# Prompt attention restructured into a burst pipeline that runs across unit boundaries, with copy pacing and sample-phase KV slots adjusted

A Trainium2 kernel in Tile, reviewed for correctness before it was run.

## The reference

~~~python
import jax, jax.numpy as jnp
from jax import lax
import numpy as np
D_MODEL = 1024
BATCH = 1
SEQ = 1024
DEPTH = 1
DEC_BATCH = 8
DEC_SEQ = 8
PAST_LEN = 4096
PAGE_SIZE = 128
CONV_CH = D_MODEL
CONV_WIDTH = 31
N_SLOTS = 8
HEAD_DIM = 64
GROUPS = ((128, 1), (512, 4), (2048, 16))
N_GROUPS = len(GROUPS)
ATT_W = N_SLOTS * HEAD_DIM
QKV_W = N_GROUPS * ATT_W
Q_BLK = 128
ALPHA = (2.0 * DEPTH) ** 0.25
BETA = (8.0 * DEPTH) ** -0.25
LN_EPS = 1e-5
SPLITS = (CONV_CH, CONV_CH, CONV_CH, QKV_W, QKV_W, QKV_W, ATT_W, D_MODEL, D_MODEL)
IN_W = sum(SPLITS)
kernel_name = "gated_conformer_dilated_alibi_deepnorm_step"
def layer_norm(x, g, b):
    xf = x.astype(jnp.float32)
    mu = xf.mean(-1, keepdims=True)
    var = jnp.square(xf - mu).mean(-1, keepdims=True)
    y = (xf - mu) * lax.rsqrt(var + LN_EPS) * g.astype(jnp.float32) + b.astype(jnp.float32)
    return y.astype(x.dtype)
def alibi_slopes():
    return 2.0 ** (-8.0 * jnp.arange(1, N_SLOTS + 1, dtype=jnp.float32) / N_SLOTS)
def in_projection(x, w_in, b_in):
    h = jnp.einsum('bsd,de->bse', x, w_in) + b_in
    offs = np.cumsum(SPLITS)[:-1].tolist()
    a_val, a_gate, z_a, q, k, v, z_b, g_a, g_b = jnp.split(h, offs, axis=-1)
    u = a_val * jax.nn.sigmoid(a_gate)
    B, S = x.shape[0], x.shape[1]
    shp = (B, S, N_GROUPS, N_SLOTS, HEAD_DIM)
    q = q.reshape(shp) * (HEAD_DIM ** -0.5)
    return u, z_a, q, k.reshape(shp), v.reshape(shp), z_b, g_a, g_b
def depthwise_valid(u_hist, conv_w):
    return lax.conv_general_dilated(u_hist, conv_w[:, None, :], window_strides=(1,), padding='VALID',
                                    dimension_numbers=('NWC', 'WIO', 'NWC'), feature_group_count=CONV_CH)
def dilated_prompt(q, k, v, window, dil, slopes):
    B, S, H, Dh = q.shape
    steps = window // dil
    span = dil * Q_BLK
    s_pad = -(-S // span) * span
    nb = s_pad // span
    pad = ((0, 0), (0, s_pad - S), (0, 0), (0, 0))
    blk = lambda t: jnp.pad(t, pad).reshape(B, nb, Q_BLK, dil, H, Dh)
    qb, kb, vb = blk(q), blk(k), blk(v)
    def with_prev(t):
        prev = jnp.pad(t[:, :-1], ((0, 0), (1, 0), (0, 0), (0, 0), (0, 0), (0, 0)))
        return jnp.concatenate([prev, t], axis=2)
    kk, vv = with_prev(kb), with_prev(vb)
    s = jnp.einsum('bnirhd,bnjrhd->bnrhij', qb, kk, preferred_element_type=jnp.float32)
    i = jnp.arange(Q_BLK)[:, None]
    j = jnp.arange(2 * Q_BLK)[None, :]
    delta = i + Q_BLK - j
    n = jnp.arange(nb)[:, None, None]
    valid = (delta >= 0) & (delta <= steps) & ((n > 0) | (j >= Q_BLK))
    bias = -slopes[:, None, None] * (delta * dil).astype(jnp.float32)
    s = jnp.where(valid[None, :, None, None], s + bias, -jnp.inf)
    lse = jax.nn.logsumexp(s, axis=-1)
    p = jnp.exp(s - lse[..., None]).astype(v.dtype)
    o = jnp.einsum('bnrhij,bnjrhd->bnirhd', p, vv)
    o = o.reshape(B, s_pad, H, Dh)[:, :S]
    lse = lse.transpose(0, 1, 4, 2, 3).reshape(B, s_pad, H)[:, :S]
    return o, lse
def dilated_sample(q, kv_buf, k, v, window, dil, slopes):
    T = q.shape[1]
    wb = kv_buf.shape[1]
    steps = window // dil
    kcat = jnp.concatenate([kv_buf[:, :, 0], k], axis=1)
    vcat = jnp.concatenate([kv_buf[:, :, 1], v], axis=1)
    jstep = jnp.arange(steps + 1)
    idx = wb + jnp.arange(T)[:, None] - jstep[None, :] * dil
    valid = idx >= 0
    idxc = jnp.maximum(idx, 0)
    kg = kcat[:, idxc]
    vg = vcat[:, idxc]
    s = jnp.einsum('bthd,btkhd->bhtk', q, kg, preferred_element_type=jnp.float32)
    s = s - slopes[:, None, None] * (jstep * dil).astype(jnp.float32)[None, None, :]
    s = jnp.where(valid, s, -jnp.inf)
    lse = jax.nn.logsumexp(s, axis=-1)
    p = jnp.exp(s - lse[..., None]).astype(v.dtype)
    o = jnp.einsum('bhtk,btkhd->bthd', p, vg)
    new_buf = jnp.stack([kcat, vcat], axis=2)[:, -wb:]
    return o, lse.transpose(0, 2, 1), new_buf
def combine_groups(outs, lses):
    o = jnp.stack(outs, axis=2)
    w = jax.nn.softmax(jnp.stack(lses, axis=2), axis=2)
    o = jnp.sum(w[..., None].astype(o.dtype) * o, axis=2)
    return o.reshape(o.shape[0], o.shape[1], ATT_W)
def merge_and_norm(x, conv_raw, attn, z_a, z_b, g_a, g_b, conv_b, conv_ln_g, conv_ln_b,
                   w_a, w_b, w_out, ln_g, ln_b):
    c = jax.nn.silu(layer_norm(conv_raw + conv_b, conv_ln_g, conv_ln_b))
    pa = jnp.einsum('bsc,cd->bsd', c * jax.nn.silu(z_a), w_a)
    pb = jnp.einsum('bsc,cd->bsd', attn * jax.nn.silu(z_b), w_b)
    m = jax.nn.sigmoid(g_a) * pa + jax.nn.sigmoid(g_b) * pb
    o = jnp.einsum('bsd,de->bse', m, w_out)
    return layer_norm(ALPHA * x + o, ln_g, ln_b)
def setup_inputs(seed: int = 0) -> dict:
    key = jax.random.key(seed)
    ks = jax.random.split(key, 20)
    f32 = jnp.float32
    nrm = lambda k, shp: jax.random.normal(k, shp, f32)
    x_prompt = nrm(ks[0], (BATCH, SEQ, D_MODEL))
    x_sample = nrm(ks[1], (DEC_BATCH, DEC_SEQ, D_MODEL))
    caches = []
    for g, (win, dil) in enumerate(GROUPS):
        wb = min(win, PAST_LEN)
        caches.append(nrm(ks[2 + g], (DEC_BATCH, wb, 2, N_SLOTS, HEAD_DIM)))
    state_conv = 0.5 * nrm(ks[5], (DEC_BATCH, CONV_WIDTH - 1, CONV_CH))
    col_scale = np.ones((IN_W,), np.float32)
    v_start = 3 * CONV_CH + 2 * QKV_W
    col_scale[v_start:v_start + QKV_W] = BETA
    w_in = nrm(ks[6], (D_MODEL, IN_W)) * (D_MODEL ** -0.5) * jnp.asarray(col_scale)
    b_in = 0.01 * nrm(ks[7], (IN_W,))
    conv_w = nrm(ks[8], (CONV_WIDTH, CONV_CH)) * (CONV_WIDTH ** -0.5)
    conv_b = 0.01 * nrm(ks[9], (CONV_CH,))
    conv_ln_g = 1.0 + 0.01 * nrm(ks[10], (CONV_CH,))
    conv_ln_b = 0.01 * nrm(ks[11], (CONV_CH,))
    w_a = nrm(ks[12], (CONV_CH, D_MODEL)) * (CONV_CH ** -0.5) * BETA
    w_b = nrm(ks[13], (ATT_W, D_MODEL)) * (ATT_W ** -0.5) * BETA
    w_out = nrm(ks[14], (D_MODEL, D_MODEL)) * (D_MODEL ** -0.5) * BETA
    ln_g = 1.0 + 0.01 * nrm(ks[15], (D_MODEL,))
    ln_b = 0.01 * nrm(ks[16], (D_MODEL,))
    return {'x_prompt': x_prompt, 'x_sample': x_sample,
            'cache_kv_w128': caches[0], 'cache_kv_w512': caches[1], 'cache_kv_w2048': caches[2],
            'state_conv': state_conv,
            'w_in': w_in, 'b_in': b_in, 'conv_w': conv_w, 'conv_b': conv_b,
            'conv_ln_g': conv_ln_g, 'conv_ln_b': conv_ln_b,
            'w_a': w_a, 'w_b': w_b, 'w_out': w_out, 'ln_g': ln_g, 'ln_b': ln_b}
def reference(x_prompt, x_sample, cache_kv_w128, cache_kv_w512, cache_kv_w2048, state_conv,
              w_in, b_in, conv_w, conv_b, conv_ln_g, conv_ln_b, w_a, w_b, w_out, ln_g, ln_b):
    slopes = alibi_slopes()
    assert DEPTH == 1
    y_p, y_s = x_prompt, x_sample
    for _layer in range(DEPTH):
        S = y_p.shape[1]
        u, z_a, q, k, v, z_b, g_a, g_b = in_projection(y_p, w_in, b_in)
        u_hist = jnp.pad(u, ((0, 0), (CONV_WIDTH - 1, 0), (0, 0)))
        conv_raw = depthwise_valid(u_hist, conv_w)
        conv_p = u_hist[:, -(CONV_WIDTH - 1):]
        outs, lses, kv_p = [], [], []
        for g, (win, dil) in enumerate(GROUPS):
            o, l = dilated_prompt(q[:, :, g], k[:, :, g], v[:, :, g], win, dil, slopes)
            outs.append(o)
            lses.append(l)
            keep = min(win, S)
            kv_p.append(jnp.stack([k[:, S - keep:, g], v[:, S - keep:, g]], axis=2))
        attn = combine_groups(outs, lses)
        y_p = merge_and_norm(y_p, conv_raw, attn, z_a, z_b, g_a, g_b, conv_b, conv_ln_g, conv_ln_b,
                             w_a, w_b, w_out, ln_g, ln_b)
        u, z_a, q, k, v, z_b, g_a, g_b = in_projection(y_s, w_in, b_in)
        u_hist = jnp.concatenate([state_conv.astype(u.dtype), u], axis=1)
        conv_raw = depthwise_valid(u_hist, conv_w)
        conv_s = u_hist[:, -(CONV_WIDTH - 1):]
        bufs = (cache_kv_w128, cache_kv_w512, cache_kv_w2048)
        outs, lses, kv_s = [], [], []
        for g, (win, dil) in enumerate(GROUPS):
            o, l, nb_ = dilated_sample(q[:, :, g], bufs[g].astype(k.dtype), k[:, :, g], v[:, :, g], win, dil, slopes)
            outs.append(o)
            lses.append(l)
            kv_s.append(nb_)
        attn = combine_groups(outs, lses)
        y_s = merge_and_norm(y_s, conv_raw, attn, z_a, z_b, g_a, g_b, conv_b, conv_ln_g, conv_ln_b,
                             w_a, w_b, w_out, ln_g, ln_b)
    return (y_p, y_s, kv_p[0], kv_p[1], kv_p[2], conv_p, kv_s[0], kv_s[1], kv_s[2], conv_s)
_first_inputs = setup_inputs
def setup_inputs(seed=0):
    import zlib
    import numpy as np
    out = dict(_first_inputs(seed))
    spreads = {}
    factors = {'b_in': 4.627,
     'conv_b': 8.0,
     'conv_ln_g': 8.0,
     'conv_ln_b': 8.0,
     'w_b': 2.926,
     'ln_g': 5.698,
     'ln_b': 5.715}
    for name, (base, spread) in spreads.items():
        noise = np.random.default_rng([zlib.crc32(name.encode()), seed]).standard_normal(out[name].shape)
        drawn = base * np.exp(spread * noise) if base else spread * noise
        out[name] = __import__('jax').numpy.asarray(drawn.astype(out[name].dtype))
    for name, factor in factors.items():
        out[name] = (out[name] * factor).astype(out[name].dtype)
    return out
_narrow_inputs = setup_inputs
def setup_inputs(seed=0):
    out = dict(_narrow_inputs(seed))
    wider = {'conv_ln_g': 12.0, 'conv_ln_b': 12.0, 'ln_g': 6.41, 'ln_b': 6.41}
    for name, times in wider.items():
        mean = out[name].mean()
        out[name] = (mean + times * (out[name] - mean)).astype(out[name].dtype)
    return out
_drawn_inputs = setup_inputs
def setup_inputs(seed=0):
    import zlib
    import numpy as np
    out = dict(_drawn_inputs(seed))
    spreads = {}
    factors = {}
    for name, (base, spread) in spreads.items():
        noise = np.random.default_rng([zlib.crc32(name.encode()), seed]).standard_normal(out[name].shape)
        drawn = base * np.exp(spread * noise) if base else spread * noise
        out[name] = __import__('jax').numpy.asarray(drawn.astype(out[name].dtype))
    for name, factor in factors.items():
        out[name] = (out[name] * factor).astype(out[name].dtype)
    return out
~~~

## The kernel before

This version passed the check below.

Parts that the change does not touch are left out, as marked.

~~~python
from contextlib import ExitStack
import numpy as np
import concourse.bass as bass
from concourse import mybir
from concourse._compat import with_exitstack
F32 = mybir.dt.float32
F32R = mybir.dt.float32r
AF = mybir.ActivationFunctionType
ALU = mybir.AluOpType
AX = mybir.AxisListType
PSUM = bass.MemoryType.PSUM
DRAM = bass.MemoryType.DRAM
P = 128
D = 1024
KT = D // P
NP_ = 1024
NS = 64
NT = NP_ + NS
CHUNKS = ((0, 384), (384, 352), (736, 352))
GROUPS = ((128, 1), (512, 4), (2048, 16))
ALPHA = 2.0 ** 0.25
EPS = 1e-5
NEG = -1e30
F_AVAL, F_AGATE, F_ZA, F_Q, F_K, F_V, F_ZB, F_GA, F_GB = 0, 8, 16, 24, 36, 48, 60, 64, 72
TCKW = {"schedule_with_timeline_sim": True}
HP = 1500
LP = -800
BURSTS = (((0, 1), (2, 3), (4, 5), (6, 7)), ((0, 1, 2, 3), (4, 5), (6, 7)), ((0, 1, 2, 3), (4, 5, 6, 7)))
SYNC = mybir.DependencyInfo(mybir.DependencyClass.Sync, mybir.DependencyReason.DATA)
V_SLOTS = (14, 15, 16, 17, 19, 21, 22, 23)
B_CONV = (2, 4, 6, 8, 11)
W_CONV = ((5,), (6,), (7,), ())
@with_exitstack
def trunk_kernel(ctx, tc, I, O):
    nc = tc.nc
    sync, act, dve, pool, pe = nc.sync, nc.scalar, nc.vector, nc.gpsimd, nc.tensor
    const = ctx.enter_context(tc.tile_pool(name="const", bufs=1))
    xs = ctx.enter_context(tc.tile_pool(name="xs", bufs=1))
    wp = ctx.enter_context(tc.tile_pool(name="wp", bufs=2))
    sp = ctx.enter_context(tc.tile_pool(name="sp", bufs=1))
    hp = ctx.enter_context(tc.tile_pool(name="hp", bufs=1))
    tiny = ctx.enter_context(tc.tile_pool(name="tiny", bufs=2))
    psm = ctx.enter_context(tc.tile_pool(name="psm", bufs=1, space=PSUM))
    dram = ctx.enter_context(tc.tile_pool(name="dram", bufs=1, space=DRAM))
# ... lines 45 to 48 left out
    def slot(i, shape, dt=F32, n="s"):
        return sp.tile(shape, dt, tag=f"S{i}", name=nm(n))
    def xslot(i, shape, dt=F32R, n="x"):
        return xs.tile(shape, dt, tag=f"X{i}", name=nm(n))
    def half(tag, shape, bufs, dt=F32):
        return hp.tile(shape, dt, tag=tag, bufs=bufs, name=nm(tag))
    def mm_ps():
        return psm.tile([P, 512], F32, tag="mm", bufs=3, name=nm("mm"))
    def s_ps():
        return psm.tile([P, 2, 512], F32, tag="S", bufs=1, name=nm("S"))
    def pt_ps():
        return psm.tile([P, 512], F32, tag="PT", bufs=2, name=nm("PT"))
    def o_ps():
        return psm.tile([P, 512], F32, tag="O", bufs=1, name=nm("O"))
    raw_first = wp.tile([P, D], F32, tag="raw", name=nm("raw"))
# ... lines 64 to 69 left out
    raw_second = wp.tile([P, D], F32, tag="raw", name=nm("raw"))
# ... lines 71 to 75 left out
    xlo = [xslot(8 + k, [P, NT]) for k in range(KT)]
    def split(dst_hi, dst_lo, src):
        h = act.activation(out=dst_hi, in_=src, func=AF.Copy)
        dve.tensor_tensor(out=dst_lo, in0=src, in1=dst_hi.bitcast(F32), op=ALU.subtract)
        return h
    def cload(name, shape):
        t = const.tile(shape, F32, name=nm(name))
        sync.dma_start(out=t, in_=I[name])
        return t
    def load_w(src, n, raw=None, parts=1):
        if raw is None:
            raw = wp.tile([P, D], F32, tag="raw", name=nm("raw"))
            sync.dma_start(out=raw[:, :n], in_=src)
        hi = wp.tile([P, D], F32R, tag="hi", name=nm("hi"))
        lo = wp.tile([P, D], F32R, tag="lo", name=nm("lo"))
# ... lines 91 to 96 left out
    for g, step in ((2, 255), (1, 252), (0, 120)):
        W = GROUPS[g][0]
# ... lines 99 to 101 left out
    credit = [0.0, 0.0]
    def pace(ins):
        credit[0] += credit[1]
        while credit[0] >= 1.0 and copies:
            credit[0] -= 1.0
            dst, src = copies.pop(0)
            with tc.issue_after(ins.ins):
                act.dma_start(out=dst, in_=src)
    w0 = load_w(None, D, raw_first, parts=4)
    for ci, (c0, cn) in enumerate(CHUNKS):
        if ci == 1:
            w1 = load_w(None, D, raw_second)
        for k in range(KT):
            split(xhi[k][:, c0:c0 + cn], xlo[k][:, c0:c0 + cn], xraw[k][:, c0:c0 + cn])
    b_sb = cload("b_in", [P, 80])
    ident = cload("ident", [P, P])
    sel = cload("sel", [P, 32])
    hmask = cload("hmask", [P, 8])
# ... lines 120 to 123 left out
    ones = const.tile([P, P], F32, name="ones")
    pool.memset(ones, 1.0 / D)
    eps = const.tile([P, 1], F32, name="eps")
    pool.memset(eps, EPS)
    bq8 = const.tile([P, 12], F32, name="bq8")
    dve.tensor_scalar(out=bq8, in0=b_sb[:, F_Q:F_Q + 12], scalar1=0.125, scalar2=None, op0=ALU.mult)
    def proj_chunk(parts, c0, cn):
        ps = mm_ps()
        ops = []
        for hi, lo, xh, xl in parts:
            for k in range(len(xh)):
                w = slice(k * P, (k + 1) * P)
                x = slice(c0, c0 + cn)
                ops += [(hi[:, w], xh[k][:, x]), (hi[:, w], xl[k][:, x]), (lo[:, w], xh[k][:, x])]
        for i, (a, b) in enumerate(ops):
            pe.matmul(ps[:, :cn], a, b, start=(i == 0), stop=(i == len(ops) - 1))
        return ps[:, :cn]
    def proj(parts, evac):
        for ci, (c0, cn) in enumerate(CHUNKS):
            evac(ci, c0, cn, proj_chunk(parts, c0, cn))
    def in_proj(f, evac, w=None):
        hi, lo = w or load_w(I["w_in"][f], D)
        proj([(hi, lo, xhi, xlo)], evac)
    def to_tile(dst, f, d, q=False):
        bias = bq8[:, f - F_Q:f - F_Q + 1] if q else b_sb[:, f:f + 1]
        def ev(ci, c0, cn, ps):
            n = min(cn, NP_ - c0)
            parts = [(dst[:, :NP_].rearrange("p (r i) -> p r i", r=d)[:, :, c0 // d:(c0 + n) // d],
                      ps[:, :n].rearrange("p (i r) -> p r i", r=d))]
            if d == 1:
                parts = [(dst[:, c0:c0 + cn], ps)]
            elif n < cn:
                parts.append((dst[:, NP_:], ps[:, n:]))
            for o, i in parts:
                act.activation(out=o, in_=i, func=AF.Identity, bias=bias, scale=0.125 if q else 1.0)
        return ev
    attn = [None] * 4
    keep = [slot(18, [P, NT], n="keep"), None, slot(20, [P, NT], n="keep")]
    qs = keep[0][:, :12 * NS].rearrange("p (g n) -> p g n", g=12)
    vn = [keep[2][:96, 512 * w:512 * w + 512] for w in range(2)]
# ... lines 164 to 166 left out
    def rotate(key, slots):
        i = rot.get(key, 0)
        rot[key] = i + 1
        return slots[i % len(slots)]
    def qtiles(g):
        out = []
        for t in range(8):
            if g == 0:
                q = slice(t * P, (t + 1) * P)
                k = slice(max(t - 1, 0) * P, (t + 1) * P)
                out.append((q, k, 2 if t else 1, [t - 1, t] if t else [t]))
            elif g == 1:
                n, r = divmod(t, 4)
                q = slice(256 * r + P * n, 256 * r + P * (n + 1))
                k = slice(256 * r, 256 * r + P * (n + 1))
                out.append((q, k, 1 + n, [r, 4 + r] if n else [r]))
            else:
                q = slice(t * P, (t + 1) * P)
                out.append((q, q, 1, [t]))
        return out
    vd = dram.tile([3, NP_, 512], F32, name="vd")
    XP = None
    def project_v(g):
        nonlocal XP
        if XP is None:
            XP = slot(10, [P, KT, 2, NS], F32R, n="xp")
            for k in range(KT):
                pool.tensor_copy(out=XP[:, k, 0], in_=xhi[k][:, NP_:])
                pool.tensor_copy(out=XP[:, k, 1], in_=xlo[k][:, NP_:])
        wh, wl = [], []
        for i in range(4):
            raw = wp.tile([P, D], F32, tag="raw", name=nm("raw"))
            sync.dma_start(out=raw, in_=I["w_v"][g, :, i * D:(i + 1) * D])
            hi = slot(V_SLOTS[2 * i], [P, 2, 512], F32R, n="vhi")
            lo = slot(V_SLOTS[2 * i + 1], [P, 2, 512], F32R, n="vlo")
            with tc.high_priority(HP):
                s = split(hi.rearrange("p a b -> p (a b)"), lo.rearrange("p a b -> p (a b)"), raw)
                pace(s)
            wh += [hi[:, j] for j in range(2)]
            wl += [lo[:, j] for j in range(2)]
        vb = slot(11, [P, 512], n="vb")
        sync.dma_start(out=vb, in_=I["b_v"][g:g + 1].to_broadcast([P, 512]))
        n0 = NP_ - min(GROUPS[g][0], NP_)
        for t in range(9):
            ps = mm_ps()
            st = slot(rotate("vst", (12, 13)), [P, 512], n="vst")
            if t < 8:
                c = slice(t * P, (t + 1) * P)
                ops = []
                for k in range(KT):
                    ops += [(xhi[k][:, c], wh[k]), (xhi[k][:, c], wl[k]), (xlo[k][:, c], wh[k])]
                for i, (a, b) in enumerate(ops):
                    pe.matmul(ps, a, b, start=(i == 0), stop=(i == len(ops) - 1))
                dve.tensor_tensor(out=st, in0=ps, in1=vb, op=ALU.add)
                pool.dma_start(out=vd[g, c], in_=st)
                if t * P >= n0:
                    pool.dma_start(out=O[f"vt{g}"][t * P - n0:(t + 1) * P - n0], in_=st)
            else:
                ops = [(XP[:, k].rearrange("p a n -> p (a n)"), w[k]) for k in range(KT) for w in (wh, wl)]
                for i, (a, b) in enumerate(ops):
                    pe.matmul(ps, a, b, start=(i == 0), stop=(i == len(ops) - 1))
                act.activation(out=st[:NS], in_=ps[NS:], func=AF.Copy)
                dve.tensor_tensor(out=st[:NS], in0=ps[:NS], in1=st[:NS], op=ALU.add)
                dve.tensor_tensor(out=st[:NS], in0=st[:NS], in1=vb[:NS], op=ALU.add)
                for w in range(2):
                    pool.tensor_copy(out=vn[w][32 * g:32 * g + 32], in_=st[32 * w:32 * w + 32])
                pool.dma_start(out=O[f"vt{g}"][NP_ - n0:], in_=st[:NS])
    def load_v(f, g):
        vt = slot(rotate("vt", (6, 7)), [P, 8, P], n="vt")
        src = vd[g, :, f * P:(f + 1) * P]
        if g == 0:
            sync.dma_start(out=vt, in_=src.rearrange("(t p) x -> p t x", p=P))
        elif g == 1:
            for n in range(2):
                sync.dma_start(out=vt[:, 4 * n:4 * n + 4],
                               in_=src[512 * n:512 * n + 512].rearrange("(i r) x -> i r x", r=4))
        else:
            d = src.rearrange("(i t b) x -> b i t x", t=8, b=2)
            for b in range(2):
                sync.dma_start(out=vt[64 * b:64 * b + 64], in_=d[b])
        return vt
    def prompt_attention(f, g, q, k, vt, scr):
        bias = half("bias", [P, 2, 256], 1)
        sync.dma_start(out=bias, in_=I["pbias"][g, f])
        st = tiny.tile([P, 8, 2, 2], F32, tag="st", bufs=4, name=nm("st"))
        og = slot(rotate("O", (8, 9, 10, 11)), [P, NP_], n="og")
        tiles = qtiles(g)
        last = None
        def scores(burst):
            nonlocal last
            off, n = {}, 0
            for t in burst:
                off[t] = n
                n += tiles[t][2] * P
            ps = s_ps()
            for t in burst:
                qc, kc, nb, _ = tiles[t]
                for h in range(2):
                    hs = slice(64 * h, 64 * h + 64)
                    with tc.high_priority(100):
                        m = pe.matmul(ps[:, h, off[t]:off[t] + nb * P], q[hs, qc], k[hs, kc], start=True, stop=True)
                    if last is not None:
                        tc.add_manual_dep(m.ins, last.ins.name, SYNC, reason="the burst starts complete")
                        last = None
            pr = half("P", [P, 2, 512], 2)
            for t in burst:
                nk = tiles[t][2] * P
                b0 = 0 if g == 2 else 256 - nk
                c = slice(off[t], off[t] + nk)
                for h in range(2):
                    last = dve.tensor_tensor_reduce(out=pr[:, h, c], in0=ps[:, h, c], in1=bias[:, h, b0:b0 + nk],
                                                    scale=-1.0, scalar=3e38, op0=ALU.add, op1=ALU.min,
                                                    accum_out=st[:, t, h, 0:1])
            return off, pr
        po = None
        made = scores(BURSTS[g][0])
        for bi, burst in enumerate(BURSTS[g]):
            off, pr = made
            if bi + 1 < len(BURSTS[g]):
                made = scores(BURSTS[g][bi + 1])
            pts = half("PT", [P, 8, P], 2)
            blocks = []
            for t in burst:
                nk = tiles[t][2] * P
                c = slice(off[t], off[t] + nk)
                for h in range(2):
                    ex = act.activation(out=pr[:, h, c], in_=pr[:, h, c], func=AF.Exp, scale=-1.0,
                                        bias=st[:, t, h, 0:1], accum_out=st[:, t, h, 1:2])
                    blocks += [(t, h, j) for j in range(tiles[t][2])]
            place = {x: i for i, x in enumerate(blocks)}
            evac = None
            for i0 in range(0, len(blocks), 4):
                part = blocks[i0:i0 + 4]
                pp = pt_ps()
                for i, (t, h, j) in enumerate(part):
                    c = off[t] + j * P
                    m = pe.transpose(pp[:, i * P:(i + 1) * P], pr[:, h, c:c + P], ident)
                    if i0 + i == 0:
                        tc.add_manual_dep(m.ins, ex.ins.name, SYNC, reason="the burst starts complete")
                src = pp[:, :len(part) * P]
                dst = pts[:, i0:i0 + len(part)].rearrange("p a b -> p (a b)")
                if i0:
                    evac = act.activation(out=dst, in_=src, func=AF.Copy)
                else:
                    dve.tensor_copy(out=dst, in_=src)
            first = True
            for t in burst:
                _, _, nb, vb = tiles[t]
                if t % 4 == 0:
                    po = o_ps()
                oc = slice((t % 4) * P, (t % 4 + 1) * P)
                for j in range(nb):
                    for h in range(2):
                        m = pe.matmul(po[64 * h:64 * h + 64, oc], vt[:, vb[j], 64 * h:64 * h + 64],
                                      pts[:, place[t, h, j]], start=(j == 0), stop=(j == nb - 1))
                        if first:
                            tc.add_manual_dep(m.ins, evac.ins.name, SYNC, reason="the burst starts complete")
                            first = False
                if t % 4 == 3:
                    t4 = t // 4
                    if g == 0:
                        dst, src = og[:, 512 * t4:512 * (t4 + 1)], po
                    elif g == 1:
                        dst = og[:, 512 * t4:512 * (t4 + 1)].rearrange("p (i r) -> p r i", r=4)
                        src = po.rearrange("p (r i) -> p r i", r=4)
                    else:
                        dst = og.rearrange("p (i c) -> p c i", c=16)[:, 8 * t4:8 * t4 + 8]
                        src = po.rearrange("p (c i) -> p c i", c=8)
                    if t4:
                        act.activation(out=dst, in_=src, func=AF.Copy)
                    else:
                        dve.tensor_copy(out=dst, in_=src)
        if g == 0:
            return og, st
        s2 = st.rearrange("p t h x -> p t (h x)")
        if g == 1:
            d = scr.rearrange("(n i r) x -> i n (r x)", n=2, r=4)
            pool.dma_start(out=d, in_=s2.rearrange("p (n r) x -> p n (r x)", n=2))
        else:
            d = scr.rearrange("(i t b) x -> b i t x", t=8, b=2)
            for b in range(2):
                pool.dma_start(out=d[b], in_=s2[64 * b:64 * b + 64])
        return og, scr
    def combine(f, res):
        stn = tiny.tile([P, 3, 8, 4], F32, tag="stn", bufs=1, name=nm("stn"))
        dve.tensor_copy(out=stn[:, 0].rearrange("p t x -> p (t x)"), in_=res[0][1].rearrange("p t h x -> p (t h x)"))
        for g in (1, 2):
            pool.dma_start(out=stn[:, g], in_=res[g][1].rearrange("(t p) x -> p t x", p=P))
        nmax = stn.rearrange("p g t (h x) -> p g t h x", x=2)[:, :, :, :, 0]
        lsum = stn.rearrange("p g t (h x) -> p g t h x", x=2)[:, :, :, :, 1]
        mn = tiny.tile([P, 8, 2], F32, tag="mn", name=nm("mn"))
        e = tiny.tile([P, 3, 8, 2], F32, tag="e", bufs=1, name=nm("e"))
        el = tiny.tile([P, 3, 8, 2], F32, tag="el", bufs=1, name=nm("el"))
        den = tiny.tile([P, 8, 2], F32, tag="den", name=nm("den"))
        w = tiny.tile([P, 3, 2, 8], F32, tag="w", name=nm("w"))
        dve.tensor_tensor(out=mn, in0=nmax[:, 0], in1=nmax[:, 1], op=ALU.min)
        dve.tensor_tensor(out=mn, in0=mn, in1=nmax[:, 2], op=ALU.min)
        for g in range(3):
            dve.tensor_tensor(out=e[:, g], in0=mn, in1=nmax[:, g], op=ALU.subtract)
        ef = e.rearrange("p g t h -> p (g t h)")
        act.activation(out=ef, in_=ef, func=AF.Exp)
        for g in range(3):
            dve.tensor_tensor(out=el[:, g], in0=e[:, g], in1=lsum[:, g], op=ALU.mult)
        dve.tensor_tensor(out=den, in0=el[:, 0], in1=el[:, 1], op=ALU.add)
        dve.tensor_tensor(out=den, in0=den, in1=el[:, 2], op=ALU.add)
        dve.reciprocal(out=den, in_=den)
        for g in range(3):
            dve.tensor_tensor(out=w[:, g].rearrange("p h t -> p t h"), in0=e[:, g], in1=den, op=ALU.mult)
        pw = pt_ps()
        pe.transpose(pw[:48, :P], w.rearrange("p g h t -> p (g h t)"), ident)
        wt = half("PT", [48, P], 2)
        act.activation(out=wt, in_=pw[:48, :P], func=AF.Copy)
        wd = dram.tile([3, 2, NP_], F32, name=nm("wd"))
        pool.dma_start(out=wd.rearrange("g h (t p) -> (g h t) p", p=P), in_=wt)
        at = attn[f]
        for g in range(3):
            wb = slot(rotate("W", (12, 13)), [P, NP_], n="wb")
            for h in range(2):
                pool.dma_start(out=wb[64 * h:64 * h + 64, :], in_=wd[g, h:h + 1, :].to_broadcast([64, NP_]))
            if g == 0:
                dve.tensor_tensor(out=at[:, :NP_], in0=res[g][0], in1=wb, op=ALU.mult)
            else:
                dve.tensor_tensor(out=wb, in0=res[g][0], in1=wb, op=ALU.mult)
                dve.tensor_tensor(out=at[:, :NP_], in0=at[:, :NP_], in1=wb, op=ALU.add)
    PAD = 30
    cvd = dram.tile([8, P, NT], F32, name="cvd")
    def conv_inputs(c):
        ub = slot(21 + c % 2, [P, PAD + NP_], n="ub")
        us = usv[c % 3]
        pool.memset(ub[:, :PAD], 0.0)
        sync.dma_start(out=us[:, :, :PAD], in_=I["state_conv"][c])
        wg = load_w(I["w_in"][F_AGATE + c], D)
# ... lines 399 to 401 left out
        def spans(c0, cn):
            n = min(cn, NP_ - c0)
            out = [(slice(0, n), ub[:, PAD + c0:PAD + c0 + n], lambda a: a)]
            if n < cn:
                out.append((slice(n, cn), us[:, :, PAD:], lambda a: a.rearrange("p (b t) -> p b t", b=8)))
            return out
        for c0, cn in CHUNKS:
            ps = proj_chunk([(*wg, xhi, xlo)], c0, cn)
            for sl, dst, view in spans(c0, cn):
                act.activation(out=dst, in_=view(ps[:, sl]), func=AF.Sigmoid, bias=bg)
        for c0, cn in CHUNKS:
            ps = proj_chunk([(*wv, xhi, xlo)], c0, cn)
            for sl, dst, view in spans(c0, cn):
                dve.scalar_tensor_tensor(out=dst, in0=view(ps[:, sl]), scalar=b, in1=dst, op0=ALU.add, op1=ALU.mult)
        pool.dma_start(out=O["convp"][c], in_=ub[:, NP_:])
        pool.dma_start(out=O["convs"][c], in_=us[:, :, 8:])
        return ub, us
    def conv(c, ub, us):
        acc = slot(23, [P, NT], n="cv")
        accs = acc[:, NP_:].rearrange("p (b t) -> p b t", b=8)
        for j in range(31):
            w = convw[:, c, j:j + 1]
            if j == 0:
                cb = convb[:, c:c + 1]
                dve.tensor_scalar(out=acc[:, :NP_], in0=ub[:, :NP_], scalar1=w, scalar2=cb, op0=ALU.mult, op1=ALU.add)
                dve.tensor_scalar(out=accs, in0=us[:, :, :8], scalar1=w, scalar2=cb, op0=ALU.mult, op1=ALU.add)
            else:
                dve.scalar_tensor_tensor(out=acc[:, :NP_], in0=ub[:, j:j + NP_], scalar=w, in1=acc[:, :NP_],
                                         op0=ALU.mult, op1=ALU.add)
                dve.scalar_tensor_tensor(out=accs, in0=us[:, :, j:j + 8], scalar=w, in1=accs,
                                         op0=ALU.mult, op1=ALU.add)
        pool.dma_start(out=cvd[c], in_=acc)
    snew = dram.tile([3, 8, NS, NS], F32, name="snew")
    def sample_new_scores(f, g, q, k):
        t = half("sb", [NS, 2, NS], 2)
        ps = s_ps()
        for h in range(2):
            hs = slice(64 * h, 64 * h + 64)
            pe.matmul(ps[:NS, h, :NS], q[hs, NP_:], k[hs, NP_:], start=True, stop=True)
        act.activation(out=t, in_=ps[:NS, :, :NS], func=AF.Copy)
        pool.dma_start(out=snew[g, 2 * f:2 * f + 2].rearrange("h q k -> q h k"), in_=t)
    credit[1] = 1.7
    todo = []
    units = [(f, g) for f in range(4) for g in range(3)]
    qk = {}
    def project_qk(u):
        first = w01.pop() if w01 else None
        f, g = units[u]
        i3, d = g * 4 + f, GROUPS[g][1]
        new = [slot(rotate("qkv", (0, 1, 2, 3, 4, 5)), [P, NT], n="qkv") for _ in range(2)]
        evs = [to_tile(new[0], F_Q + i3, d, q=True), to_tile(new[1], F_K + i3, d)]
        if first:
            for c0, cn in CHUNKS:
                for (w, ev) in zip(first, evs):
                    ev(0, c0, cn, proj_chunk([(*w, xhi, xlo)], c0, cn))
        else:
            in_proj(F_Q + i3, evs[0])
            in_proj(F_K + i3, evs[1])
        pool.tensor_copy(out=qs[:, i3, :], in_=new[0][:, NP_:])
        t = new[1]
        dst, n = O[f"kt{g}"][f], min(GROUPS[g][0], NP_)
        if g == 1:
            pool.dma_start(out=dst[:, :n].rearrange("p (r i) -> p r i", r=4),
                           in_=t[:, :NP_].rearrange("p (r i) -> p r i", r=4)[:, :, P:])
            pool.dma_start(out=dst[:, n:], in_=t[:, NP_:])
        else:
            pool.dma_start(out=dst, in_=t[:, NP_ - n:])
        qk[u] = new
    w01 = [(w0, w1)]
    project_qk(0)
    project_qk(1)
    project_v(0)
    for u, (f, g) in enumerate(units):
        if g == 0:
            res = []
        q, k = qk.pop(u)
        sample_new_scores(f, g, q, k)
        scr = None if g == 0 else dram.tile([NP_, 4], F32, name=nm("scr"))
        res.append(prompt_attention(f, g, q, k, load_v(f, g), scr))
        if g == 0 and todo:
            combine(*todo.pop())
        if u + 2 < len(units):
            project_qk(u + 2)
        if u < 2:
            project_v(u + 1)
            if u == 1:
                keep[1] = slot(19, [P, NT], n="keep")
                usv += [keep[i][:, c:c + 304].rearrange("p (b t) -> p b t", b=8)
                        for i, c in ((0, 12 * NS), (1, 0), (1, 304))]
        if u in B_CONV:
            c = B_CONV.index(u)
            cu = conv_inputs(c)
            with tc.high_priority(LP):
                conv(c, *cu)
        if g == 2:
            attn[f] = slot(14 + f, [P, NT], n="attn")
            todo.append((f, res))
    sbias = slot(6, [P, D], n="sbias")
    sync.dma_start(out=sbias, in_=I["sbias"])
    qf = slot(7, [P, 4, 2, P], n="qf01")
    qf2 = slot(8, [P, 512], n="qf2").rearrange("p (f n) -> p f n", f=4)
    pool.memset(qf, 0.0)
    pool.memset(qf2, 0.0)
    def qfull(g):
        return qf[:, :, g] if g < 2 else qf2
    kvs = [0, 1, 2]
    odt = []
    def kv_load(src, shape):
        t = slot(rotate("kv", kvs), shape, n="kv")
        landed.append(sync.dma_start(out=t, in_=src))
        return t
    landed = []
    def after_load(m):
        tc.add_manual_dep(m.ins, landed[-1].ins.name, SYNC, reason="the burst starts complete")
    def sample_scores(pr):
        w = pr // 2
        nb = half("bias", [P, 96], 1)
        sync.dma_start(out=nb, in_=I["nbias"][:, pr])
        sn = half("sb", [P, 3, 32], 2)
        for r in range(4):
            for g in range(3):
                sync.dma_start(out=sn[32 * r:32 * r + 32, g],
                               in_=snew[g, :, 16 * pr + r:16 * pr + 16:4, 32 * w:32 * w + 32].rearrange("h j k -> j h k"))
        sn = sn.rearrange("p g k -> p (g k)")
        for g in range(3):
            for h2 in range(2):
                hs = slice(64 * h2, 64 * h2 + 64)
                for f in range(4):
                    pool.tensor_copy(
                        out=qfull(g)[hs, f].rearrange("p (r j h) -> p r j h", r=4, j=4)[:, :, :, 2 * f + h2],
                        in_=qs[hs, g * 4 + f, 16 * pr:16 * pr + 16].rearrange("p (j r) -> p r j", r=4))
        ps = s_ps()
        s3, s21 = ps[:, 0], ps[:, 1]
        for f in range(4):
            kt = [kv_load(I["g3k"][pr, f, r2], [P, 2, 512]) for r2 in range(2)]
            for r in range(4):
                rr = slice(32 * r, 32 * r + 32)
                m = pe.matmul(s3[rr, :], qfull(2)[:, f, rr], kt[r // 2][:, r % 2], start=(f == 0), stop=(f == 3),
                              tile_position=(0, rr.start))
                if r == 0:
                    after_load(m)
        for f in range(4):
            kt = kv_load(I["g2k"][pr, f], [P, 4, 256])
            for r in range(4):
                rr = slice(32 * r, 32 * r + 32)
                pe.matmul(s21[rr, :256], qfull(1)[:, f, rr], kt[:, r], start=(f == 0), stop=(f == 3),
                          tile_position=(0, rr.start))
        kt = kv_load(I["g1k"][pr], [P, 4, 256])
        for f in range(4):
            pe.matmul(s21[:, 256:], qfull(0)[:, f], kt[:, f], start=(f == 0), stop=(f == 3))
        s32 = half("P", [P, 2, 512], 2)
        sx = [s32[:, 0], s32[:, 1], sn]
        mx = tiny.tile([P, 8], F32, tag="mx", name=nm("mx"))
        for i, (ps, n, bi) in enumerate(((s3, 512, sbias[:, :512]), (s21, 512, sbias[:, 512:]),
                                         (sn, 96, nb))):
            dve.tensor_tensor_reduce(out=sx[i], in0=ps[:, :n], in1=bi, scale=-1.0, scalar=3e38,
                                     op0=ALU.add, op1=ALU.min, accum_out=mx[:, i:i + 1])
        dve.tensor_reduce(out=mx[:, 3:4], in_=mx[:, 0:3], axis=AX.X, op=ALU.min)
        for i in range(3):
            act.activation(out=sx[i], in_=sx[i], func=AF.Exp, scale=-1.0, bias=mx[:, 3:4],
                           accum_out=mx[:, 4 + i:5 + i])
        dve.tensor_reduce(out=mx[:, 7:8], in_=mx[:, 4:7], axis=AX.X, op=ALU.add)
        dve.reciprocal(out=mx[:, 7:8], in_=mx[:, 7:8])
        return sx, mx
    def sample_values(pr, sx, mx):
        ptw = half("PT", [P, 2, 4, P], 2)
        pts = [ptw[:, 0], ptw[:, 1]]
        for i in range(2):
            pp = pt_ps()
            for j in range(4):
                pe.transpose(pp[:, j * P:(j + 1) * P], sx[i][:, j * P:(j + 1) * P], ident)
            dve.tensor_copy(out=pts[i].rearrange("p a b -> p (a b)"), in_=pp)
        pp = pt_ps()
        pe.transpose(pp[:96, :P], sx[2], ident)
        ptn = half("sb", [96, P], 2)
        act.activation(out=ptn, in_=pp[:96, :P], func=AF.Copy)
        po = o_ps()
        for j in range(4):
            vt = [kv_load(I["g3v"][pr, j, r2], [P, 2, 512]) for r2 in range(2)]
            for r in range(4):
                rr = slice(32 * r, 32 * r + 32)
                m = pe.matmul(po[rr, :], pts[0][:, j, rr], vt[r // 2][:, r % 2], start=(j == 0), stop=False,
                              tile_position=(0, rr.start), skip_group_check=True)
                if r == 0:
                    after_load(m)
        for b2 in range(2):
            vt = [kv_load(I["g2v"][pr, b2, r2], [P, 2, 512]) for r2 in range(2)]
            for r in range(4):
                rr = slice(32 * r, 32 * r + 32)
                m = pe.matmul(po[rr, :], pts[1][:, b2, rr], vt[r // 2][:, r % 2], start=False, stop=False,
                              tile_position=(0, rr.start), skip_group_check=True)
                if r == 0:
                    after_load(m)
        vt = kv_load(I["g1v"][pr], [P, 2, 512])
        for b2 in range(2):
            pe.matmul(po, pts[1][:, 2 + b2], vt[:, b2], start=False, stop=False, skip_group_check=True)
        pe.matmul(po, ptn, vn[pr // 2], start=False, stop=True, skip_group_check=True)
        od = odt[pr // 2][:, pr % 2]
        dve.scalar_tensor_tensor(out=od.rearrange("p (h d) -> p h d", h=8),
                                 in0=po.rearrange("p (h d) -> p h d", h=8), scalar=mx[:, 7:8],
                                 in1=hmask.unsqueeze(2).to_broadcast([P, 8, 64]),
                                 op0=ALU.mult, op1=ALU.mult)
    def sample_out():
        pa = o_ps()
        for pr in range(4):
            pe.matmul(pa[32 * pr:32 * pr + 32], sel, odt[pr // 2][:, pr % 2], start=True, stop=True,
                      tile_position=(0, 32 * pr))
        tok = half("P", [P, 512], 2)
        dve.tensor_copy(out=tok, in_=pa)
        pt = pt_ps()
        for f in range(4):
            pe.transpose(pt[:, f * P:(f + 1) * P], tok[:, f * P:(f + 1) * P], ident)
        for f in range(4):
            act.activation(out=attn[f][:, NP_:].rearrange("p (a t) -> p a t", a=4),
                           in_=pt[:, f * P:(f + 1) * P].rearrange("p (a t) -> p a t", a=4)[:, :, :16], func=AF.Copy)
    sga = dram.tile([8, P, NT], F32, name="sga")
    sgb = dram.tile([8, P, NT], F32, name="sgb")
    sza = dram.tile([8, P, NT], F32, name="sza")
    def gate(f, func, dst):
        st = slot(rotate("gst", GST), [P, NT], n="gst")
        def ev(ci, c0, cn, ps):
            act.activation(out=st[:, c0:c0 + cn], in_=ps, func=func, bias=b_sb[:, f:f + 1])
        in_proj(f, ev)
        pool.dma_start(out=dst, in_=st)
    GST = [3, 4]
    gates = ([(F_GB + i, AF.Sigmoid, sgb[i]) for i in range(8)] + [(F_GA + i, AF.Sigmoid, sga[i]) for i in range(8)]
             + [(F_ZA + i, AF.Silu, sza[i]) for i in range(8)])
    credit[1] = 0.0
    for pr in range(4):
        sc = sample_scores(pr)
        if pr == 0:
            combine(*todo.pop())
            kvs += [9, 10, 11]
            odt += [slot(12 + i, [P, 2, 512], n="od") for i in range(2)]
        for c in W_CONV[pr]:
            u = conv_inputs(c)
            with tc.high_priority(LP):
                conv(c, *u)
        sample_values(pr, *sc)
        for _ in range(4):
            gate(*gates.pop(0))
    sample_out()
    credit[1] = 1.25
    GST[:] = [4, 5]
    cv = []
# ... lines 647 to 694 left out
    for f in range(4):
# ... lines 696 to 706 left out
        gate(*gates.pop(0))
    def ld(tag, src, c0, cn):
        t = half(tag, [P, 384], 2)
        sync.dma_start(out=t[:, :cn], in_=src[:, c0:c0 + cn])
# ... lines 711 to 739 left out
    for k in range(8):
        raw = wp.tile([P, D], F32, tag="raw", name=nm("raw"))
# ... lines 742 to 754 left out
    for t in range(9):
        n = min(P, NT - t * P)
        mh = wp.tile([P, 8, P], F32R, tag="hi", name=nm("mh"))
        ml = wp.tile([P, 8, P], F32R, tag="lo", name=nm("ml"))
        for k in range(8):
            split(mh[:, k, :n], ml[:, k, :n], tf[k][:, t * P:t * P + n])
        xr = wp.tile([P, D], F32, tag="raw", name=nm("xr"))
        sync.dma_start(out=xr[:n], in_=I["x"][t * P:t * P + n])
        r = xslot(8 + t % 2, [P, D], F32, n="r")
        bs = tiny.tile([P, 2, 6], F32, tag="bs", name=nm("bs"))
# ... lines 765 to 774 left out
        mv = tiny.tile([P, 8], F32, tag="mv", name=nm("mv"))
# ... lines 776 to 866 left out
_OUTS = {"y": (NT, D), "convp": (8, P, 30), "convs": (8, P, 8, 30)}
# ... lines 868 to 891 left out
def kernel(**inputs):
# ... lines 893 to 897 left out
    ins = {k: nc.dram_tensor(f"in_{k}_dram", v.shape, mybir.dt.from_np(v.dtype), kind="ExternalInput").ap()
           for k, v in arrays.items()}
    outs = {k: nc.dram_tensor(f"out_{k}_dram", s, F32, kind="ExternalOutput").ap() for k, s in _OUTS.items()}
# ... lines 901 to 906 left out
~~~

## The change

The prompt attention loop becomes a software pipeline over bursts of query tiles. Each visit transposes the newest burst's probabilities, multiplies the burst before it by V, and issues the next burst's scores, so the tensor engine always has a row of ready work. The pipeline carries over from one (head pair, group) unit to the next and is drained by two empty visits before the sample phase. The cache copies start after the first V projection, and the sample K/V stream gets a fourth slot from its start.

~~~diff
--- before.py
+++ after.py
@@ -244,110 +244,124 @@
             d = src.rearrange("(i t b) x -> b i t x", t=8, b=2)
             for b in range(2):
                 sync.dma_start(out=vt[64 * b:64 * b + 64], in_=d[b])
         return vt
+    pipe = []
+    def visit(burst=None):
+        with tc.high_priority(700):
+            gate = pipe[-1]["exp"] if pipe else None
+            if pipe and "pts" not in pipe[-1]:
+                transposes(pipe[-1])
+            if len(pipe) == 2 or burst is None:
+                values(pipe.pop(0), gate)
+            if burst:
+                scores(burst, gate)
+                pipe.append(burst)
+    def together(m, gate):
+        tc.add_manual_dep(m.ins, gate.ins.name, SYNC, reason="the row starts complete")
+    def scores(x, gate):
+        un = x["unit"]
+        g, q, k, st, tiles = un["g"], un["q"], un["k"], un["st"], un["tiles"]
+        off, n = {}, 0
+        for t in x["tiles"]:
+            off[t] = n
+            n += tiles[t][2] * P
+        ps = s_ps()
+        for t in x["tiles"]:
+            qc, kc, nb, _ = tiles[t]
+            for h in range(2):
+                hs = slice(64 * h, 64 * h + 64)
+                m = pe.matmul(ps[:, h, off[t]:off[t] + nb * P], q[hs, qc], k[hs, kc], start=True, stop=True)
+                if gate is not None:
+                    together(m, gate)
+                    gate = None
+        pr = half("P", [P, 2, 512], 2)
+        for t in x["tiles"]:
+            nk = tiles[t][2] * P
+            b0 = 0 if g == 2 else 256 - nk
+            c = slice(off[t], off[t] + nk)
+            for h in range(2):
+                dve.tensor_tensor_reduce(out=pr[:, h, c], in0=ps[:, h, c], in1=un["bias"][:, h, b0:b0 + nk],
+                                         scale=-1.0, scalar=3e38, op0=ALU.add, op1=ALU.min,
+                                         accum_out=st[:, t, h, 0:1])
+        blocks = []
+        for t in x["tiles"]:
+            c = slice(off[t], off[t] + tiles[t][2] * P)
+            for h in range(2):
+                x["exp"] = act.activation(out=pr[:, h, c], in_=pr[:, h, c], func=AF.Exp, scale=-1.0,
+                                          bias=st[:, t, h, 0:1], accum_out=st[:, t, h, 1:2])
+                blocks += [(t, h, j, off[t] + j * P) for j in range(tiles[t][2])]
+        x["pr"], x["blocks"] = pr, blocks
+    def transposes(x):
+        blocks = x["blocks"]
+        pts = half("PT", [P, 8, P], 2)
+        for i0 in range(0, len(blocks), 4):
+            part = blocks[i0:i0 + 4]
+            pp = pt_ps()
+            for i, (t, h, j, c) in enumerate(part):
+                m = pe.transpose(pp[:, i * P:(i + 1) * P], x["pr"][:, h, c:c + P], ident)
+                if i0 + i == 0:
+                    together(m, x["exp"])
+            src = pp[:, :len(part) * P]
+            dst = pts[:, i0:i0 + len(part)].rearrange("p a b -> p (a b)")
+            if i0:
+                x["evac"] = act.activation(out=dst, in_=src, func=AF.Copy)
+            else:
+                dve.tensor_copy(out=dst, in_=src)
+        x["pts"] = pts
+    def values(x, gate):
+        un = x["unit"]
+        g, og, vt = un["g"], un["og"], un["vt"]
+        place = {b[:3]: i for i, b in enumerate(x["blocks"])}
+        first = True
+        for t in x["tiles"]:
+            _, _, nb, vb = un["tiles"][t]
+            if t % 4 == 0:
+                un["po"] = o_ps()
+            po = un["po"]
+            oc = slice((t % 4) * P, (t % 4 + 1) * P)
+            for j in range(nb):
+                for h in range(2):
+                    m = pe.matmul(po[64 * h:64 * h + 64, oc], vt[:, vb[j], 64 * h:64 * h + 64],
+                                  x["pts"][:, place[t, h, j]], start=(j == 0), stop=(j == nb - 1))
+                    if first:
+                        together(m, x["evac"])
+                        if gate is not None and gate is not x["exp"]:
+                            together(m, gate)
+                        first = False
+            if t % 4 == 3:
+                t4 = t // 4
+                if g == 0:
+                    dst, src = og[:, 512 * t4:512 * (t4 + 1)], po
+                elif g == 1:
+                    dst = og[:, 512 * t4:512 * (t4 + 1)].rearrange("p (i r) -> p r i", r=4)
+                    src = po.rearrange("p (r i) -> p r i", r=4)
+                else:
+                    dst = og.rearrange("p (i c) -> p c i", c=16)[:, 8 * t4:8 * t4 + 8]
+                    src = po.rearrange("p (c i) -> p c i", c=8)
+                if t4:
+                    act.activation(out=dst, in_=src, func=AF.Copy)
+                else:
+                    dve.tensor_copy(out=dst, in_=src)
+        if t == 7 and g:
+            s2 = un["st"].rearrange("p t h x -> p t (h x)")
+            scr = un["scr"]
+            if g == 1:
+                d = scr.rearrange("(n i r) x -> i n (r x)", n=2, r=4)
+                pool.dma_start(out=d, in_=s2.rearrange("p (n r) x -> p n (r x)", n=2))
+            else:
+                d = scr.rearrange("(i t b) x -> b i t x", t=8, b=2)
+                for b in range(2):
+                    pool.dma_start(out=d[b], in_=s2[64 * b:64 * b + 64])
     def prompt_attention(f, g, q, k, vt, scr):
         bias = half("bias", [P, 2, 256], 1)
         sync.dma_start(out=bias, in_=I["pbias"][g, f])
         st = tiny.tile([P, 8, 2, 2], F32, tag="st", bufs=4, name=nm("st"))
         og = slot(rotate("O", (8, 9, 10, 11)), [P, NP_], n="og")
-        tiles = qtiles(g)
-        last = None
-        def scores(burst):
-            nonlocal last
-            off, n = {}, 0
-            for t in burst:
-                off[t] = n
-                n += tiles[t][2] * P
-            ps = s_ps()
-            for t in burst:
-                qc, kc, nb, _ = tiles[t]
-                for h in range(2):
-                    hs = slice(64 * h, 64 * h + 64)
-                    with tc.high_priority(100):
-                        m = pe.matmul(ps[:, h, off[t]:off[t] + nb * P], q[hs, qc], k[hs, kc], start=True, stop=True)
-                    if last is not None:
-                        tc.add_manual_dep(m.ins, last.ins.name, SYNC, reason="the burst starts complete")
-                        last = None
-            pr = half("P", [P, 2, 512], 2)
-            for t in burst:
-                nk = tiles[t][2] * P
-                b0 = 0 if g == 2 else 256 - nk
-                c = slice(off[t], off[t] + nk)
-                for h in range(2):
-                    last = dve.tensor_tensor_reduce(out=pr[:, h, c], in0=ps[:, h, c], in1=bias[:, h, b0:b0 + nk],
-                                                    scale=-1.0, scalar=3e38, op0=ALU.add, op1=ALU.min,
-                                                    accum_out=st[:, t, h, 0:1])
-            return off, pr
-        po = None
-        made = scores(BURSTS[g][0])
-        for bi, burst in enumerate(BURSTS[g]):
-            off, pr = made
-            if bi + 1 < len(BURSTS[g]):
-                made = scores(BURSTS[g][bi + 1])
-            pts = half("PT", [P, 8, P], 2)
-            blocks = []
-            for t in burst:
-                nk = tiles[t][2] * P
-                c = slice(off[t], off[t] + nk)
-                for h in range(2):
-                    ex = act.activation(out=pr[:, h, c], in_=pr[:, h, c], func=AF.Exp, scale=-1.0,
-                                        bias=st[:, t, h, 0:1], accum_out=st[:, t, h, 1:2])
-                    blocks += [(t, h, j) for j in range(tiles[t][2])]
-            place = {x: i for i, x in enumerate(blocks)}
-            evac = None
-            for i0 in range(0, len(blocks), 4):
-                part = blocks[i0:i0 + 4]
-                pp = pt_ps()
-                for i, (t, h, j) in enumerate(part):
-                    c = off[t] + j * P
-                    m = pe.transpose(pp[:, i * P:(i + 1) * P], pr[:, h, c:c + P], ident)
-                    if i0 + i == 0:
-                        tc.add_manual_dep(m.ins, ex.ins.name, SYNC, reason="the burst starts complete")
-                src = pp[:, :len(part) * P]
-                dst = pts[:, i0:i0 + len(part)].rearrange("p a b -> p (a b)")
-                if i0:
-                    evac = act.activation(out=dst, in_=src, func=AF.Copy)
-                else:
-                    dve.tensor_copy(out=dst, in_=src)
-            first = True
-            for t in burst:
-                _, _, nb, vb = tiles[t]
-                if t % 4 == 0:
-                    po = o_ps()
-                oc = slice((t % 4) * P, (t % 4 + 1) * P)
-                for j in range(nb):
-                    for h in range(2):
-                        m = pe.matmul(po[64 * h:64 * h + 64, oc], vt[:, vb[j], 64 * h:64 * h + 64],
-                                      pts[:, place[t, h, j]], start=(j == 0), stop=(j == nb - 1))
-                        if first:
-                            tc.add_manual_dep(m.ins, evac.ins.name, SYNC, reason="the burst starts complete")
-                            first = False
-                if t % 4 == 3:
-                    t4 = t // 4
-                    if g == 0:
-                        dst, src = og[:, 512 * t4:512 * (t4 + 1)], po
-                    elif g == 1:
-                        dst = og[:, 512 * t4:512 * (t4 + 1)].rearrange("p (i r) -> p r i", r=4)
-                        src = po.rearrange("p (r i) -> p r i", r=4)
-                    else:
-                        dst = og.rearrange("p (i c) -> p c i", c=16)[:, 8 * t4:8 * t4 + 8]
-                        src = po.rearrange("p (c i) -> p c i", c=8)
-                    if t4:
-                        act.activation(out=dst, in_=src, func=AF.Copy)
-                    else:
-                        dve.tensor_copy(out=dst, in_=src)
-        if g == 0:
-            return og, st
-        s2 = st.rearrange("p t h x -> p t (h x)")
-        if g == 1:
-            d = scr.rearrange("(n i r) x -> i n (r x)", n=2, r=4)
-            pool.dma_start(out=d, in_=s2.rearrange("p (n r) x -> p n (r x)", n=2))
-        else:
-            d = scr.rearrange("(i t b) x -> b i t x", t=8, b=2)
-            for b in range(2):
-                pool.dma_start(out=d[b], in_=s2[64 * b:64 * b + 64])
-        return og, scr
+        un = {"g": g, "q": q, "k": k, "vt": vt, "scr": scr, "bias": bias, "st": st, "og": og, "tiles": qtiles(g)}
+        for b in BURSTS[g]:
+            visit({"unit": un, "tiles": b})
+        return og, st if g == 0 else scr
     def combine(f, res):
         stn = tiny.tile([P, 3, 8, 4], F32, tag="stn", bufs=1, name=nm("stn"))
         dve.tensor_copy(out=stn[:, 0].rearrange("p t x -> p (t x)"), in_=res[0][1].rearrange("p t h x -> p (t h x)"))
         for g in (1, 2):
@@ -439,9 +453,8 @@
             hs = slice(64 * h, 64 * h + 64)
             pe.matmul(ps[:NS, h, :NS], q[hs, NP_:], k[hs, NP_:], start=True, stop=True)
         act.activation(out=t, in_=ps[:NS, :, :NS], func=AF.Copy)
         pool.dma_start(out=snew[g, 2 * f:2 * f + 2].rearrange("h q k -> q h k"), in_=t)
-    credit[1] = 1.7
     todo = []
     units = [(f, g) for f in range(4) for g in range(3)]
     qk = {}
     def project_qk(u):
@@ -470,8 +483,9 @@
     w01 = [(w0, w1)]
     project_qk(0)
     project_qk(1)
     project_v(0)
+    credit[1] = 1.7
     for u, (f, g) in enumerate(units):
         if g == 0:
             res = []
         q, k = qk.pop(u)
@@ -495,17 +509,19 @@
                 conv(c, *cu)
         if g == 2:
             attn[f] = slot(14 + f, [P, NT], n="attn")
             todo.append((f, res))
+    visit()
+    visit()
     sbias = slot(6, [P, D], n="sbias")
     sync.dma_start(out=sbias, in_=I["sbias"])
     qf = slot(7, [P, 4, 2, P], n="qf01")
     qf2 = slot(8, [P, 512], n="qf2").rearrange("p (f n) -> p f n", f=4)
     pool.memset(qf, 0.0)
     pool.memset(qf2, 0.0)
     def qfull(g):
         return qf[:, :, g] if g < 2 else qf2
-    kvs = [0, 1, 2]
+    kvs = [0, 1, 2, 5]
     odt = []
     def kv_load(src, shape):
         t = slot(rotate("kv", kvs), shape, n="kv")
         landed.append(sync.dma_start(out=t, in_=src))
~~~

## The check

The check is the build for the chip, then a run in the instruction-level simulator with its race detector on. The run must end, and the outputs must be finite and agree with the reference within bounds. The ways it can end:

A. it passes
B. a data race: two accesses to the same memory (SBUF, PSUM or DRAM) that nothing orders, a PSUM bank conflict among them
C. a semaphore race: a wait that different increments can meet, or an increment or clear that is not ordered with a wait and can change what the wait sees
D. deadlock or hang: instructions wait on each other for ever, whether the build finds the cycle, the simulator stops, or the run times out
E. NaN or inf turns up in an output or on the way
F. wrong values: finite, but they differ from the reference by more than the check allows
G. a read of memory that was never written or still holds another tile's data, or an access out of bounds
H. the build refuses the kernel: no space, an operand or instruction that the hardware rules do not allow, or a check of the builder such as low-precision accumulation
I. the chip stops the program with an error

## The review, before the run

**Pipeline order.** With bursts b0, b1, ..., visit n runs `transposes(b[n-1])`, `values(b[n-2])`, then `scores(b[n])`. The two final `visit()` calls run the transposes of the last burst and the values of the last two bursts. In the second, `gate is not x["exp"]` skips a redundant edge. Every manual edge names an instruction traced earlier: values(b[n-2]) waits on exp(b[n-1]), which never waits on values(b[n-2]). There is no cycle.

**`x["evac"]`.** It exists only when a burst has more than four blocks. Group 0's first burst has 2·(1+2) = 6, and every other burst has 8. It is always set before `values`.

**Half tiles.**
- `P` (2 buffers): the last reader is `transposes`, one visit later and before the next `scores`. Safe.
- `PT` (2 buffers): pts(b[n-1]) is first written while pts(b[n-2]) is still unread, so two are live.
- `combine` also takes a `PT` buffer for `wt`. It runs after four group-0 visits, when only the second-newest burst holds a pts tile. The next `transposes` waits at most for the `wt` DMA, which depends on nothing later.
- `bias` (1 buffer): all scores of a unit run inside its own `prompt_attention`. Safe.

**PSUM.** mm 3 + S 2 + PT 2 + O 1 = 8 banks, unchanged. `values` runs first in, first out, and `un["po"]` opens at t%4==0 and is evacuated at t%4==3, so one O buffer is enough. The two `h` halves occupy different quadrants, and each accumulation group closes before the next `start` in its bank and quadrant.

**Longer-lived slots.**
- `vt` in S6/S7: load_v for unit u needs unit u-2's values finished. Every unit has at least two bursts, so unit u-1's first two visits finish them.
- `og` in S8..S11: og(u) needs og(u-4) released. og4 is first written in unit 4, after combine(0) in unit 3. og7 is written in unit 7, after combine(1) in unit 6. og10 is written in unit 10, after combine(2) in unit 9. og2 takes S10 in unit 3, after XP's last use in `project_v(2)`.
- `st` (4 buffers): at unit 3's first score, st0, st2 and perhaps st1 are live, plus the new one. Four fit, and combine(0) frees st0 before unit 4.
- q/k: unit u+2 reuses unit u-1's slots, whose scores, kt DMAs and new-token scores all precede it.

**Results reaching combine.** Unit (f,2)'s last values, including the `scr` DMA under `if t == 7 and g`, run in unit (f+1,0)'s second visit. `combine` follows the fourth. For f=3, the drain precedes it. `return og, st if g == 0 else scr` parses as (og, conditional). Correct.

**Sample phase.** S5 last held unit 11's k (rotation index 23 mod 6 = 5). `GST` is [3, 4] until after `sample_out`, so S5 is free. The first pair makes 13 K loads. When the list grows to 7, index 13 maps to S11, freed by combine(3), and index 14 maps to S0, whose tile was already consumed. The two `r2` loads of one list never share a slot. sbias and qf take S6 and S7 after the drain.

**Numerics and reads.** Offsets, bias slices, scales and accumulations are the old ones. Blocks now carry their column, and `b[:3]` keeps the old key. Only written columns of `pr` and `pts` are read.

**Least trusted place.** Moving `credit[1] = 1.7` after `project_v(0)` loses about 6 paced steps, roughly 10 cache copies. If the list is about 88 long, some 23 remain for the 1.25 stage. Eight gates plus the output weight loads should cover about 19 steps, and a drain may exist in omitted lines, but this is not visible. Second is the scheduler under `tc.high_priority(700)`. Every slot wait points backward in code order, so no slot deadlock should form.

A 0.86, B 0.02, C 0.005, D 0.035, E 0.015, F 0.025, G 0.015, H 0.02, I 0.005

Forecast: A

## The result

The version passed the check. It also gave the right result on a Trainium2 chip.

## Which parts matter

Each of these was run through the same check:

- the change without its part at lines 253 to 349 (from `tiles = qtiles(g)`) of the kernel before: was refused by the build ("IndexError: pop from empty list /   line 1011, in kernel: trunk_kernel(tc, ins, outs) /   line 606, in trunk_kernel: visit()")
- the change without its part at lines 443 to 443 (from `credit[1] = 1.7`) of the kernel before: passed the check

## Why

The version passes, and the printed code supports that on each point counted below. The two part-removed runs settle little about ordering.

**Order of a visit.** With bursts counted b0, b1, and so on, visit n traces `transposes(pipe[-1])` for b[n-1], `values(pipe.pop(0), gate)` for b[n-2], then `scores(burst, gate)` for b[n]. The gate is the last exponential of b[n-1], traced one visit earlier. The `exp` and `evac` instructions that `together` names are all traced before the instruction that waits on them, and the check found no cycle. On the last drain the gate is the burst's own exponential, and `gate is not x["exp"]` drops the extra edge.

**Buffers of two.** `P` of b[n-1] is last read by the transposes of visit n, before `scores` takes a `P` for b[n]. `PT` holds at most two live burst tiles inside a visit: b[n-1] is written while b[n-2] is still unread. `wt` in `combine` borrows the one freed by the last values. One more burst held between transposes and values would leave three `PT` burst tiles live inside a visit in code order, against two buffers (not run).

**Tiles that outlive their unit.** `vt` alternates between S6 and S7, so `load_v` of unit u needs the values of unit u-2 finished. These end in the first two visits of unit u-1. The shortest unit has two bursts, `((0, 1, 2, 3), (4, 5, 6, 7))`, so the count fits with nothing spare. A deeper pipeline would make `load_v` wait on values traced after it (not run). `bias` has one buffer, but all scores of a unit stay inside its own `prompt_attention`.

**Output slots.** `og` of unit u takes the slot of unit u-4. The tight cases are units 4, 7 and 10. Their first evacuation comes in that unit's own visits, after the `combine` of units 3, 6 and 9 has read the old tile.

**Results before use.** Unit (f, 2) hands `scr` to `combine` before its last values have run. The store sits under `if t == 7 and g` and is traced in the second visit of unit (f+1, 0). `combine` comes after the fourth. For f = 3 the two `visit()` calls do this. With one call, the last burst would leave half of `og` unwritten and `scr` unstored, which `combine` then reads (not run).

**PSUM.** The tags take 3 + 2 + 2 + 1 = 8 banks. Values run first in, first out, so the single `O` bank belongs to one half-unit at a time. The two heads write partitions 0–63 and 64–127, and within a head one tile's group stops before the next starts.

**Sample slots.** S5 last held the k of unit 11 (rotation index 23, 23 mod 6 = 5), whose scores precede the drain. The gates use S3 and S4 until `GST[:] = [4, 5]`. After 13 loads the list grows to seven, so index 13 goes to S11, which `combine` has just released, and index 14 to S0, whose load is consumed by earlier code.

**The runs.** Keeping the old loop but not the new filling gives "pop from empty list" at `visit()`: the drain needs the pipeline's own entries. It says nothing about depth or slots. Keeping the early `credit[1] = 1.7` also passes, so moving it is not needed for a right result.

**Not settled.** No run shown varied the pipeline depth, the gates, the priority of 700 or the slot list on its own. Where the remaining cache copies are issued lies in lines left out.

## On a chip

The version also gave the right result on a Trainium2 chip, so the values there are not in question for the run made. The Trainium skill's page "PSUM — Partial Sum Buffer" says that a mistake in accumulation groups sharing a bank and quadrant raises no error on the chip and shows only in a comparison, and that comparison came out right. Nothing shown tells whether the new pipeline is faster.

## The review in hindsight

The forecast was right. The deciding step was counting each tile's last reader in visits rather than in units: "Every unit has at least two bursts, so unit u-1's first two visits finish them." The same counting covers `PT` and the path of `scr` into `combine`; `og` and `st` are counted against the unit in which `combine` runs.

The place given least trust, the moved `credit[1] = 1.7`, did no harm. The version passes with the move, and the run that kept the early line passes too. The worry rested on lines left out, and the review said so.

One small gap is real. The review places sbias and qf in S6 and S7 but never checks S8, which `qf2` takes. S8 last held the `og` of unit 8, and `combine` read it in unit 9, so it was free.

The remark on `tc.high_priority(700)` argues that slot waits point backward in code order. The counts given there support that for the tags listed, and no run tested it further.

## What to carry to other kernels

When a loop becomes a pipeline that runs past the end of its unit, recount every tile by the visit of its last reader, using the shortest unit, and compare with the buffers of its tag. Check that every result handed on early, such as a scratch tensor returned before its store, is produced before its first reader in code order. Fill and drain belong together: here the drain without the new filling was refused by the build with a pop from an empty list. For PSUM, check that groups sharing a bank and quadrant close before the next one starts, since the Trainium skill's PSUM page says the chip raises no error there.
